# A change to a kernel

A Trainium2 kernel in Tile. Each change is traced through the code before it is run; then its result is given, and at the end why.

## The inputs

From the reference program:

~~~python
D_MODEL = 1024
BATCH = 1
SEQ = 512
DEPTH = 2
HEAD_DIM = 64
N_HEADS = 8
N_KV = 2
HPG = N_HEADS // N_KV
ATTN_W = N_HEADS * HEAD_DIM
KV_W = N_KV * HEAD_DIM
CONV_CH = D_MODEL - ATTN_W
CONV_W = 3
D_MIX = ATTN_W + CONV_CH
CMP_BLOCK = 32
CMP_STRIDE = 16
CMP_HIDDEN = 256
SEL_BLOCK = 64
SEL_TOPN = 16
WINDOW = 512
WIN_QBLOCK = 128
SEL_QCHUNK = 64
D_FF = 2816
N_EXPERTS = 8
TOP_K = 2
D_FF_EXPERT = 1408
N_DENSE = (DEPTH + 1) // 2
N_MOE = DEPTH // 2
ALPHA = (2 * DEPTH) ** 0.25
BETA = (8 * DEPTH) ** -0.25
LN_EPS = 1e-5
NEG = -1e30
FORCE = 1e9
SPLIT_WIDTHS = (ATTN_W, KV_W, KV_W, KV_W, KV_W, KV_W, KV_W, 3 * N_HEADS, CONV_CH, CONV_CH, CONV_CH)
D_IN = sum(SPLIT_WIDTHS)
DEPTH_2 = 1
D_RNN = 1024
RNN_BLOCKS = 8
RNN_BLOCK_W = D_RNN // RNN_BLOCKS
CONV_W_2 = 4
LRU_C = 8.0
HEAD_DIM_2 = 128
D_ATTN = N_HEADS * HEAD_DIM_2
ROT_DIM = HEAD_DIM_2 // 4
ROPE_THETA = 500000.0
DILATED_GROUPS = ((128, 1), (512, 4), (2048, 16))
NEG_INF = -1e30
D_IN_2 = sum(IN_WIDTHS)
def setup_inputs(seed=0):
    out = dict(first_inputs(seed))
    for name, value in second_inputs(seed + 1).items():
        if name != "x":
            out[name + "_2"] = value
    return out
def setup_inputs(seed=0):
    import zlib
    import numpy as np
    out = dict(_drawn_inputs(seed))
    spreads = {}
    factors = {'cmp_pos': 3.45,
     'cmp_b1': 8.0,
     'cmp_b2': 7.091,
     'g_norm_2': 8.0,
     'b_mod_2': 6.474,
     'b_gate_2': 42.957,
     'conv_b_2': 8.0,
     'b_a_2': 64.0,
     'b_x_2': 64.0,
     'g_final_2': 8.01}
    for name, (base, spread) in spreads.items():
        noise = np.random.default_rng([zlib.crc32(name.encode()), seed]).standard_normal(out[name].shape)
        drawn = base * np.exp(spread * noise) if base else spread * noise
        out[name] = jnp.asarray(drawn.astype(out[name].dtype))
    for name, factor in factors.items():
        out[name] = (out[name] * factor).astype(out[name].dtype)
    return out
~~~

## The kernel

This version passes the check below. Parts that the changes do not touch are left out, as marked.

~~~python
import math
from contextlib import ExitStack
import numpy as np
import concourse.bass as bass
import concourse.tile as tile
from concourse import mybir
from concourse._compat import with_exitstack
F32 = mybir.dt.float32
F32R = mybir.dt.float32r
BF16 = mybir.dt.bfloat16
I32 = mybir.dt.int32
U32 = mybir.dt.uint32
AF = mybir.ActivationFunctionType
ALU = mybir.AluOpType
AX = mybir.AxisListType
PSUM = bass.MemoryType.PSUM
DRAM = bass.MemoryType.DRAM
D = 1024
S = 512
NT = S // 128
KT = D // 128
HD = 64
NH = 8
D_FF = 2816
NE = 8
FE = 1408
ALPHA = 4.0 ** 0.25
LN_EPS = 1e-5
RMS_EPS = 1e-6
BIG = 1e30
CAP = 160
SC2 = 128 ** -0.5
C_ID, C_CMP, C_TOK, C_INVF, C_SGN, C_VALID, C_E8, C_MH, C_SPARE, C_PART, C_QUART = (
    0, 128, 256, 260, 261, 262, 263, 271, 272, 274, 275)
N_CONST = 279
def shape_constants():
    p = np.arange(128)
    c = np.zeros((128, N_CONST), np.float32)
    c[:, C_ID:C_ID + 128] = np.eye(128)
    n = np.arange(32)
    for qt in range(NT):
        ok = (16 * n + 31)[None, :] <= (qt * 128 + p)[:, None]
        c[:, C_CMP + 32 * qt:C_CMP + 32 * qt + 32] = np.where(ok, 0.0, BIG)
        c[:, C_TOK + qt] = qt * 128 + p
    inv = 500000.0 ** (-np.arange(0, 32, 2, dtype=np.float32) / np.float32(32))
    c[:, C_INVF] = inv[p % 16]
    c[:, C_SGN] = np.where(p % 32 < 16, -1.0, 1.0)
    c[:, C_VALID] = p >= 31
    c[:, C_E8:C_E8 + 8] = np.arange(8)
    c[:, C_SPARE] = S + p
    c[:, C_SPARE + 1] = S + 128 + p % 32
    c[:, C_PART] = p // 32
    c[:, C_QUART:C_QUART + 4] = p[:, None] // 32 == np.arange(4)
    c[:, C_MH] = -0.5
    d = 384 + p[:, None] - np.arange(512)[None, :]
    m = np.zeros((4, 128, 512), np.float32)
    m[3] = np.arange(512)
    m[2, :, 0:128] = p[:, None] < p[None, :]
    m[2, :, 128:256] = 1 + np.arange(128)
    m[2, :, 256:384] = 129 + np.arange(128) % 32
    m[0] = np.where(d >= 0, 0.0, BIG)
    cnt = ((d >= 0) & (d <= 128)).astype(np.int64) + ((d >= 0) & (d % 4 == 0)) + ((d >= 0) & (d % 16 == 0))
    m[1] = np.where(cnt > 0, -np.log(np.maximum(cnt, 1)), BIG)
    return c, m
class Fill:
    def __init__(self, steps):
        self.steps, self.debt = steps, 0.0
    def run(self, ns):
        self.debt += ns
        while self.debt > 0:
            d = next(self.steps, None)
            if d is None:
                self.debt = 0.0
                return
            self.debt -= d
    def rest(self):
        for _ in self.steps:
            pass
class Net:
    def __init__(self, ctx, tc, a):
        self.tc, self.nc, self.a = tc, tc.nc, a
        self.n = 0
        self.turn, self.acc = 0, ["g", "g", "o", "o"]
        self.sb = ctx.enter_context(tc.tile_pool(name="sb", bufs=1))
        self.ps = ctx.enter_context(tc.tile_pool(name="ps", bufs=1, space=PSUM))
        self.gaps = {"whi": 64, "ms": 64}
        self.top = None
        self.space("hp")
        ctx.callback(lambda: self.top.close())
        self.ring = 0
        self.dr = ctx.enter_context(tc.tile_pool(name="dr", bufs=1, space=DRAM))
        self.bufs = {"raw": 3, "whi": 2, "wlo": 2, "u16": 4, "hT": 1, "tm": 8, "ms": 6,
                     "g": 2, "o": 2, "s": 2, "t": 2, "sm": 24, "st": 6, "h": 4}
    def space(self, name):
        if self.top is not None:
            self.top.close()
        self.top = ExitStack()
        self.hp = self.top.enter_context(self.tc.tile_pool(name=name, bufs=1, reuse_waits="tile"))
    def t(self, shape, dt=F32, tag=None, pool=None, bufs=None):
        if tag in self.gaps:
            before = self.gaps.pop(tag)
            if before:
                self.t([128, before // 4])
        self.n += 1
        name = f"t{self.n}"
        if tag is None:
            return (pool or self.sb).tile(shape, dt, name=name, tag=name, bufs=1)
        return (pool or self.sb).tile(shape, dt, name=name, tag=tag, bufs=bufs or self.bufs[tag])
    def p(self, tag, shape=(128, 512)):
        self.n += 1
        return self.ps.tile(list(shape), F32, name=f"p{self.n}", tag=tag, bufs=self.bufs[tag])
    def bank(self):
        self.turn += 1
        return self.p(self.acc[self.turn % len(self.acc)])
    def setup(self):
        nc, a = self.nc, self.a
        c = self.t([128, N_CONST])
        nc.scalar.dma_start(out=c, in_=a["consts"])
        self.c = c
        self.ident = c[:, C_ID:C_ID + 128]
        self.ones = self.t([128, 128])
        nc.vector.memset(self.ones, 1.0)
    def params(self):
        nc, a = self.nc, self.a
        r1 = self.t([128, 128], tag="tm")
        nc.sync.dma_start(out=r1[0:64], in_=a["cmp_pos"].rearrange("l i (r p) d -> (l i r) (p d)", p=2))
        nc.sync.dma_start(out=r1[64:72], in_=a["cmp_b1"].rearrange("l i (m q) -> (l i m) q", q=128))
        nc.sync.dma_start(out=r1[72:96], in_=a["conv_w"].rearrange("l i (c q) -> (l i c) q", q=128))
        for j in range(2):
            nc.sync.dma_start(out=r1[96:100, 64 * j:64 * j + 64], in_=a["cmp_b2"].rearrange("l i d -> (l i) d"))
        nc.sync.dma_start(out=r1[100:108], in_=a["c_2"].rearrange("o (k q) -> (o k) q", q=128))
        nc.sync.dma_start(out=r1[108:116], in_=a["lam_2"].rearrange("o (k q) -> (o k) q", q=128))
        nc.sync.dma_start(out=r1[116:124], in_=a["conv_b_2"].rearrange("o (k q) -> (o k) q", q=128))
        r2 = self.t([128, 128], tag="tm")
        nc.sync.dma_start(out=r2[0:32], in_=a["conv_w_2"].rearrange("o i (k q) -> (o i k) q", q=128))
        nc.sync.dma_start(out=r2[32:40], in_=a["b_a_2"].rearrange("o k q -> (o k) q"))
        nc.sync.dma_start(out=r2[40:48], in_=a["b_x_2"].rearrange("o k q -> (o k) q"))
        nc.sync.dma_start(out=r2[48:64], in_=a["b_gate_2"].rearrange("o (k q) -> (o k) q", q=128))
        ps = self.p("t")
        nc.tensor.transpose(ps[:, 0:124], r1[0:124], self.ident[0:124, 0:124])
        nc.tensor.transpose(ps[:, 128:192], r2[0:64], self.ident[0:64, 0:64])
        pr = self.t([128, 192])
        nc.vector.tensor_copy(pr[:, 0:124], ps[:, 0:124])
        nc.vector.tensor_copy(pr[:, 128:192], ps[:, 128:192])
        self.pr = pr
        self.hb = self.t([128, 32])
        nc.vector.tensor_scalar(self.hb, pr[:, 160:192], 0.5, None, op0=ALU.mult)
    def decay(self):
        nc, pr = self.nc, self.pr
        lam = pr[:, 108:116]
        w = [self.t([128, 8], tag="sm") for _ in range(6)]
        nc.scalar.activation(w[0], lam, AF.Abs)
        nc.scalar.activation(w[1], w[0], AF.Exp, scale=-1.0)
        nc.vector.tensor_scalar(w[2], w[1], 1.0, None, op0=ALU.add)
        nc.scalar.activation(w[0], w[2], AF.Ln)
        nc.vector.tensor_scalar(w[2], w[2], -1.0, None, op0=ALU.add)
        nc.vector.tensor_scalar(w[3], w[2], 0.0, None, op0=ALU.is_equal)
        nc.vector.tensor_add(w[2], w[2], w[3])
        nc.vector.reciprocal(w[4], w[2])
        nc.vector.tensor_mul(w[0], w[0], w[1])
        nc.vector.tensor_mul(w[0], w[0], w[4])
        nc.vector.tensor_mul(w[3], w[3], w[1])
        nc.vector.tensor_add(w[0], w[0], w[3])
        nc.vector.tensor_scalar(w[5], lam, -1.0, 0.0, op0=ALU.mult, op1=ALU.max)
        nc.vector.tensor_add(w[0], w[0], w[5])
        self.sp8 = self.t([128, 16])
        nc.vector.tensor_scalar(self.sp8[:, 0:8], w[0], 8.0, None, op0=ALU.mult)
        nc.vector.tensor_scalar(self.sp8[:, 8:16], w[0], -8.0, None, op0=ALU.mult)
    def weights(self, shape, dt=F32):
        own = self.ring % 6 < 3
        self.ring += 1
        return self.t(shape, dt, tag="raw", pool=self.sb if own else self.hp)
    def load(self, views, split=True, after=None, ring=False):
        nc = self.nc
        k = views[0].shape[0] // 128
        w = sum(v.shape[1] for v in views)
        raw = self.weights([128, k, w]) if ring else self.t([128, k, w], tag="raw")
        if after is not None:
            nc.gpsimd.tensor_copy(raw[0:1, 0, 0:len(views) * views[0].shape[1]:views[0].shape[1]], after[0:1].broadcast_to([1, len(views)]))
        o = 0
        for v in views:
            nc.sync.dma_start(out=raw[:, :, o:o + v.shape[1]], in_=v.rearrange("(k p) c -> p k c", p=128))
            o += v.shape[1]
        return self.split(raw) if split else raw
    def ahead(self, items):
        nxt = None
        for views in items:
            cur, nxt = nxt, self.load(views)
            if cur is not None:
                yield cur
        yield nxt
    def split(self, raw):
        nc = self.nc
        k, w = raw.shape[1], raw.shape[2]
        hi = self.t([128, k, w], F32R, tag="whi")
        lo = self.t([128, k, w], F32R, tag="wlo")
        step = max(1, k // 2) if k > 1 else 1
        for o in range(0, k, step):
            e = min(k, o + step)
            nc.scalar.activation(hi[:, o:e], raw[:, o:e], AF.Copy)
            nc.vector.tensor_sub(lo[:, o:e], raw[:, o:e], hi[:, o:e].bitcast(F32))
        return hi, lo, raw
    def gemm_t(self, *args, **kw):
        for _ in self.gemm_steps(*args, **kw):
            pass
    def gemm_steps(self, w, x, evac, m0=0, halves=False):
        nc = self.nc
        ws = w if isinstance(w, list) else [w]
        jobs = []
        for hi, lo, _ in ws:
            width = hi.shape[2]
            jobs += [(hi, lo, m * 128, min(width, m * 128 + 128)) for m in range((width + 127) // 128)]
        kt = ws[0][0].shape[1]
        if halves:
            order = [(m, s) for s in ((0, 256), (256, 512)) for m in range(len(jobs))]
        else:
            order = [(m, (0, S)) for m in range(len(jobs))]
        banks = {}
        for m, (n0, n1) in order:
            hi, lo, c0, c1 = jobs[m]
            if m not in banks:
                banks[m] = self.bank()
            ps = banks[m]
            for k in range(kt):
                xh, xl = x(k)
                o = ps[0:c1 - c0, n0:n1]
                nc.tensor.matmul(o, lo[:, k, c0:c1], xh[:, n0:n1], start=k == 0, stop=False)
                nc.tensor.matmul(o, hi[:, k, c0:c1], xl[:, n0:n1], start=False, stop=False)
                nc.tensor.matmul(o, hi[:, k, c0:c1], xh[:, n0:n1], start=False, stop=k == kt - 1)
                if k < kt - 1 or n1 < S:
                    yield 1.265 * (n1 - n0)
            if n1 == S:
                evac(m0 + m, ps)
                yield 1.265 * (n1 - n0)
    def mm_tok(self, o, w, x, t, kk, k0, first, last):
        nc = self.nc
        hi, lo = w[0], w[1]
        ts = slice(t * 128, t * 128 + 128)
        for k in kk:
            xh, xl = x(k0 + k)
            f = first and k == kk[0]
            e = last and k == kk[-1]
            nc.tensor.matmul(o, xl[:, ts], hi[:, k], start=f, stop=False)
            nc.tensor.matmul(o, xh[:, ts], lo[:, k], start=False, stop=False)
            nc.tensor.matmul(o, xh[:, ts], hi[:, k], start=False, stop=e)
    def wide(self, w, x, kt, evac, banks=None):
        for n in range(w.shape[1] // 512):
            pss = [self.bank() for t in range(NT)]
            for k0 in range(0, kt, 4):
                k1 = min(kt, k0 + 4)
                wt = self.load([w[128 * k0:128 * k1, 512 * n:512 * n + 512]])
                for t in range(NT):
                    self.mm_tok(pss[t], wt, x, t, range(k1 - k0), k0, k0 == 0, k1 == kt)
                    if k1 == kt:
                        evac(t, n, pss[t])
            yield n
    def bcast(self, *rows, eng=None, after=None):
        g = self.t([128, len(rows), D], tag="u16")
        if after is not None:
            self.nc.vector.tensor_copy(g[0:1, :, 0:1], after[0:1, 0:2, 0:1])
        for i, row in enumerate(rows):
            (eng or self.nc.gpsimd).dma_start(out=g[:, i], in_=row.partition_broadcast(128))
        return [g[:, i] for i in range(len(rows))]
    def rstd(self, var, eps, scale=1.0):
        nc = self.nc
        v = self.t([128, 2], tag="sm")
        nc.vector.tensor_scalar(v[:, 0:1], var, scale, eps, op0=ALU.mult, op1=ALU.add)
        nc.gpsimd.tensor_tensor(v[:, 1:2], v[:, 0:1], self.c[:, C_MH:C_MH + 1], op=ALU.pow)
        return v[:, 1:2]
    def stats(self, n=4):
        return self.t([128, n, 6], tag="st")
    def ln(self, h, st, g, b):
        nc = self.nc
        mv = self.t([128, 2], tag="sm")
        nc.vector.bn_aggr(mv, st)
        r = self.rstd(mv[:, 1:2], LN_EPS)
        nc.vector.scalar_tensor_tensor(h, h, mv[:, 0:1], g, op0=ALU.subtract, op1=ALU.mult)
        nc.vector.scalar_tensor_tensor(h, h, r, b, op0=ALU.mult, op1=ALU.add)
    def rms_scale(self, h, junk):
        nc = self.nc
        ms = self.t([128, 1], tag="sm")
        nc.scalar.activation(junk, h, AF.Square, accum_out=ms)
        return self.rstd(ms, RMS_EPS, 1.0 / D)
    def bn(self, st, h):
        for c in range(2):
            self.nc.vector.bn_stats(st[:, c], h[:, 512 * c:512 * c + 512])
    def to_t(self, h, t, xt, plain=False):
        nc = self.nc
        ts = slice(t * 128, t * 128 + 128)
        for half in range(2):
            ps = self.p("t", (128, 4, 128))
            for j in range(4):
                k = half * 4 + j
                nc.tensor.transpose(ps[:, j], h[:, k * 128:k * 128 + 128], self.ident)
            kk = slice(half * 4, half * 4 + 4)
            if plain:
                nc.scalar.activation(xt[:, kk, ts], ps, AF.Copy)
            else:
                nc.scalar.activation(xt[:, kk, 0, ts], ps, AF.Copy)
                nc.vector.tensor_sub(xt[:, kk, 1, ts], ps, xt[:, kk, 0, ts].bitcast(F32))
    def new_xt(self):
        xt = self.t([128, KT, 2, S], F32R, tag="hT", pool=self.hp)
        return xt, lambda k: (xt[:, k, 0], xt[:, k, 1])
    def unit(self, n=4):
        return self.t([128, n, 2, S], F32R, tag="u16")
    @staticmethod
    def cat(units):
        return lambda k: (units[k // 4][:, k % 4, 0], units[k // 4][:, k % 4, 1])
    def rows(self, eng, *srcs):
        t = self.t([8 * len(srcs), 128], tag="s5", bufs=4)
        for i, r in enumerate(srcs):
            eng.dma_start(out=t[8 * i:8 * i + 8], in_=r.rearrange("(k q) -> k q", q=128))
        return t
    def columns(self, rows):
        nc = self.nc
        n = rows.shape[0]
        pt = self.p("t")
        nc.tensor.transpose(pt[:, 0:n], rows, self.ident[0:n, 0:n])
        c = self.t([128, n // 8, KT], tag="mc", bufs=1)
        nc.vector.tensor_copy(c, pt[:, 0:n].rearrange("p (r k) -> p r k", k=KT))
        return c
# ... lines 322 to 362 left out
    def ln_in_rest(self):
        nc = self.nc
        g, b = self.bcast(self.a["ln_in_g"], self.a["ln_in_b"], eng=nc.sync)
        for h in self.h:
            nc.vector.tensor_mul(h, h, g)
            nc.vector.tensor_add(h, h, b)
# ... lines 369 to 382 left out
    def compress(self, l, wins, ps, rs):
        nc, a = self.nc, self.a
        for r0 in rs:
            w = self.load([a["cmp_w1"][l, i, 128 * r0:128 * r0 + 512] for i in range(2)], split=False)
            for r in range(r0, r0 + 4):
                for j in range(4):
                    i = j // 2
                    nc.tensor.matmul(ps[32 * j:32 * j + 32], wins[i][:, r, j % 2], w[:, r - r0, 256 * i:256 * i + 256],
                                     start=r == 0, stop=r == 15)
# ... lines 392 to 430 left out
        def ev_c(m, ps):
            k = cu[:, m, 0].rearrange("q (g s) -> q g s", g=2)
            for g in range(2):
                nc.scalar.activation(k[0:64, g], ps[64 * g:64 * g + 64], AF.Copy)
                nc.vector.tensor_copy(k[64:128, g, 0:S - 1], ps[64 * g:64 * g + 64, 1:S])
        self.gemm_t(self.load([w[:, 512:768]]), x, ev_c, halves=True)
        kx = self.t([128, 2, 2, 2, S], F32R, tag="u16")
        def ev_k(m, ps):
            for g in range(2):
                src = ps[64 * g:64 * g + 64]
                for r in range(2):
                    rows = slice(64 * r, 64 * r + 64)
                    nc.scalar.activation(kx[rows, g, 0, m], src, AF.Copy)
                    nc.vector.tensor_sub(kx[rows, g, 1, m], src, kx[rows, g, 0, m].bitcast(F32))
# ... lines 445 to 449 left out
        def ev_q(m, ps):
            for j in range(2):
                hh = 2 * m + j
                src = ps[64 * j:64 * j + 64]
                nc.scalar.activation(qx[0:64, hh], src, AF.Copy, scale=-0.125)
                nc.vector.scalar_tensor_tensor(qx[64:128, hh], src, -0.125, qx[0:64, hh].bitcast(F32), op0=ALU.mult, op1=ALU.subtract)
        wins = self.windows(l, cu)
        hc = self.p("s")[:, 0:256]
        for ch in range(2):
            self.gemm_t(self.load([w[:, 256 * ch:256 * ch + 256]]), x, ev_q, m0=2 * ch)
            if ch == 0 and l == 0:
                self.ln_in_rest()
            self.compress(l, wins, hc, (8 * ch, 8 * ch + 4))
        w2 = self.t([128, 2, 128], tag="w2", bufs=1)
        w2v = self.t([128, 2, 64], tag="s5", bufs=4)
        w2s = a["cmp_w2"][l].rearrange("i (m q) d -> i q m d", q=128)
        for j in range(2):
            nc.sync.dma_start(out=w2[:, :, 64 * j:64 * j + 64], in_=w2s[0])
        nc.sync.dma_start(out=w2v, in_=w2s[1])
        b2v = self.t([1, 64], tag="b2", bufs=1)
        nc.sync.dma_start(out=b2v, in_=a["cmp_b2"][l, 1:2])
        vt = [self.t([128, NT, 128], tag="ms") for _ in range(2)]
        gt = self.t([128, NT, 24], tag="gt", bufs=1)
        wa = [self.load([w[k0:k1, 896:1024], w[k0:k1, 1152:1304]]) for k0, k1 in ((0, 896), (896, 1024))]
        for t in range(NT):
            ps = self.bank()
            self.mm_tok(ps[:, 0:280], wa[0], x, t, range(7), 0, True, False)
            self.mm_tok(ps[:, 0:280], wa[1], x, t, range(1), 7, False, True)
            for b in range(2):
                nc.scalar.activation(vt[b][:, t], ps[:, 128 * b:128 * b + 128], AF.Copy)
            nc.scalar.activation(gt[:, t], ps[:, 256:280], AF.Tanh, scale=0.5)
            if t == 0:
                hid = self.compress_rest(l, hc)
            if t == 2:
                self.compressed_kv(l, hid, w2, w2v, b2v)
        nc.vector.tensor_scalar(gt, gt, 0.5, 0.5, op0=ALU.mult, op1=ALU.add)
        cm = self.t([128, S], tag="ms")
        nc.sync.dma_start(out=cm, in_=a["masks"][0])
        ot = self.unit()
        cv = self.unit()
        self.acc = ["g"]
        fill = Fill(self.conv_steps(l, w, x, cv))
        self.attention(kx, qx, vt, gt, cm, ot, fill)
        fill.rest()
        self.acc = ["g", "g", "o", "o"]
        self.mixed = (a["w_o"][l], self.cat([ot, cv]))
    def attention(self, kx, qx, vt, gt, cm, ot, fill):
        nc, c = self.nc, self.c
        pct = [self.t([128, S], tag="ms") for _ in range(2)]
        gates = gt.rearrange("p t (b h) -> p t b h", b=3)
        def compressed(g):
            sp = self.p("s")
            for h in range(4):
                nc.tensor.matmul(sp[32 * h:32 * h + 32], self.kc[:, g], qx[:, 4 * g + h].bitcast(F32), start=True, stop=True)
            s = self.t([128, S], tag="tm")
            nc.scalar.activation(s, sp, AF.Copy)
            return s
        def softmax(g, s):
            sp = self.p("t", (128, NT, 4, 32))
            for qt in range(NT):
                nc.tensor.transpose(sp[:, qt].rearrange("p h n -> p (h n)"), s[:, 128 * qt:128 * qt + 128], self.ident)
            e = self.t([128, NT, 4, 32], tag="tm")
            st = self.t([128, 3, NT, 4], tag="s5", bufs=4)
            mask = c[:, C_CMP:C_CMP + 128].rearrange("p (t n) -> p t n", t=NT).unsqueeze(2).broadcast_to([128, NT, 4, 32])
            nc.vector.tensor_tensor(e, sp, mask, op=ALU.add)
            nc.vector.tensor_reduce(st[:, 0], e, axis=AX.X, op=ALU.min)
            nc.vector.tensor_tensor(e, st[:, 0].unsqueeze(3).broadcast_to([128, NT, 4, 32]), e, op=ALU.subtract)
            nc.scalar.activation(e, e, AF.Exp)
            nc.vector.tensor_reduce(st[:, 1], e, axis=AX.X, op=ALU.add)
            nc.vector.reciprocal(st[:, 2], st[:, 1])
            nc.vector.tensor_mul(st[:, 2], st[:, 2], gates[:, :, 0, 4 * g:4 * g + 4])
            nc.vector.tensor_scalar(st[:, 2, 0], st[:, 2, 0], c[:, C_VALID:C_VALID + 1], None, op0=ALU.mult)
            nc.vector.tensor_tensor(e, e, st[:, 2].unsqueeze(3).broadcast_to([128, NT, 4, 32]), op=ALU.mult)
            return e
        def turned(g, e):
            pt = self.p("t", (128, NT, 128))
            for qt in range(NT):
                nc.tensor.transpose(pt[:, qt], e[:, qt].rearrange("p h n -> p (h n)"), self.ident)
            nc.scalar.activation(pct[g], pt.rearrange("p t q -> p (t q)"), AF.Copy)
        ss = [compressed(g) for g in range(2)]
        fill.run(1500)
        es = [softmax(g, ss[g]) for g in range(2)]
        fill.run(4000)
        for g in range(2):
            turned(g, es[g])
        items = []
        for pair in range(4):
            items.append((pair, 0, (0, 1), (0, 1)))
            items += [(pair, 1, (b,), (0, 1)) for b in range(2)]
            items += [(pair, qt, (b,), (j,)) for qt in (2, 3) for b in range(2) for j in range(2)]
        live = {}
        pos = {}
        def scores(i):
            pair, qt, bs, js = items[i]
            n = 128 * qt + 128
            g = pair // 2
            qs = slice(128 * qt, n)
            sp = self.p("s", (128, len(js), len(bs), n))
            p = self.t([128, len(js), len(bs), n], tag="tm")
            st = self.t([128, 3, len(bs), len(js)], tag="sm")
            for x, j in enumerate(js):
                hh = 2 * pair + j
                for part in range(2):
                    k = kx[:, g, part, bs[0]:bs[-1] + 1, 0:n]
                    nc.tensor.matmul(sp[:, x], qx[:, hh, qs], k, start=part == 0, stop=part == 1)
            for y in range(len(bs)):
                for x in range(len(js)):
                    nc.vector.tensor_tensor_reduce(out=p[:, x, y], in0=sp[:, x, y], in1=cm[:, 512 - n:512], scale=1.0,
                                                   scalar=3e38, op0=ALU.add, op1=ALU.min, accum_out=st[:, 0, y, x:x + 1])
                    nc.scalar.activation(p[:, x, y], p[:, x, y], AF.Exp, bias=st[:, 0, y, x:x + 1], scale=-1.0, accum_out=st[:, 1, y, x:x + 1])
            nc.vector.reciprocal(st[:, 2], st[:, 1])
            nc.vector.tensor_mul(st[:, 2], st[:, 2], gates[:, qt, 1 + bs[0]:2 + bs[-1], 2 * pair + js[0]:2 * pair + js[-1] + 1])
            for y in range(len(bs)):
                for x in range(len(js)):
                    nc.vector.tensor_scalar(p[:, x, y], p[:, x, y], st[:, 2, y, x:x + 1], None, op0=ALU.mult)
            live[i] = p
        def turn(i):
            pair, qt, bs, js = items[i]
            p = live.pop(i)
            nk = qt + 1
            pt = self.p("t", (128, len(js), len(bs), nk, 128))
            for x in range(len(js)):
                for y in range(len(bs)):
                    for k in range(nk):
                        nc.tensor.transpose(pt[:, x, y, k], p[:, x, y, 128 * k:128 * k + 128], self.ident)
            ts = self.t([128, len(js), len(bs), nk, 128], tag="tm")
            nc.scalar.activation(ts, pt, AF.Copy)
            for x, j in enumerate(js):
                for y, b in enumerate(bs):
                    pos[pair, qt, b, j] = ts[:, x, y]
        def values(i):
            pair, qt, bs, js = items[i]
            if js[-1] == 0:
                return
            g = pair // 2
            if qt == 0:
                self.po = self.p("o")
            o = self.po[:, 128 * qt:128 * qt + 128]
            if bs[0] == 0:
                for j in range(2):
                    hh = (2 * pair + j) % 4
                    nc.tensor.matmul(o[64 * j:64 * j + 64], self.vbd[:, g, 64 * hh:64 * hh + 64], pct[g][:, 128 * qt:128 * qt + 128],
                                     start=True, stop=False)
            for b in bs:
                for k in range(qt + 1):
                    for j in range(2):
                        nc.tensor.matmul(o[64 * j:64 * j + 64], vt[b][:, k, 64 * g:64 * g + 64], pos[pair, qt, b, j][:, k],
                                         start=False, stop=b == 1 and k == qt)
            if qt == NT - 1 and bs[-1] == 1:
                nc.scalar.activation(ot[:, pair, 0], self.po, AF.Copy)
                nc.vector.tensor_sub(ot[:, pair, 1], self.po, ot[:, pair, 0].bitcast(F32))
        for i in range(len(items) + 3):
            if i < len(items):
                scores(i)
                fill.run(600)
            if 0 <= i - 2 < len(items):
                turn(i - 2)
                fill.run(600)
            if i >= 3:
                values(i - 3)
    def conv_steps(self, l, w, x, cv):
        nc, pr = self.nc, self.pr
        for half in range(2):
            us, ys = [], []
            def ev_u(m, ps):
                u = self.t([128, S], tag="tm")
                nc.scalar.activation(u, ps, AF.Copy)
                us.append(u)
            def ev_c(m, ps):
                u = us[m]
                nc.vector.tensor_mul(u, u, ps)
                y = self.t([128, S], tag="tm")
                ct = 2 * half + m
                tap = [pr[:, 72 + (l * 3 + i) * 4 + ct:73 + (l * 3 + i) * 4 + ct] for i in range(3)]
                nc.scalar.activation(y, u, AF.Identity, scale=tap[2])
                for i in range(2):
                    d = 2 - i
                    nc.vector.scalar_tensor_tensor(y[:, d:], u[:, 0:S - d], tap[i], y[:, d:], op0=ALU.mult, op1=ALU.add)
                ys.append(y)
            def ev_b(m, ps):
                y = ys[m]
                ct = 2 * half + m
                nc.vector.tensor_mul(y, y, ps)
                nc.scalar.activation(cv[:, ct, 0], y, AF.Copy)
                nc.vector.tensor_sub(cv[:, ct, 1], y, cv[:, ct, 0].bitcast(F32))
            for base, ev in ((1304, ev_u), (2328, ev_c), (1816, ev_b)):
                o = base + 256 * half
                yield from self.gemm_steps(self.load([w[:, o:o + 256]]), x, ev)
    def out_ln(self, w, x, g_row, b_row, route=False):
        nc = self.nc
        sts = [self.stats(2) for _ in range(NT)]
        if not route:
            g, b = self.bcast(g_row, b_row)
            xt, self.x = self.new_xt()
            self.xt = xt
        before, at = [], []
        def evac(t, n, ps):
            h = self.h[t]
            cs = slice(512 * n, 512 * n + 512)
            nc.vector.scalar_tensor_tensor(h[:, cs], h[:, cs], ALPHA, ps, op0=ALU.mult, op1=ALU.add)
            nc.vector.bn_stats(sts[t][:, n], h[:, cs])
            if not route:
                if n == 1:
                    self.ln(h, sts[t], g, b)
                    self.to_t(h, t, xt)
                return
            if before:
                self.route_turn(*before[-1])
            if t == NT - 1 and n == 1:
                self.route_turn(t, n)
            if n == 1:
                mv = self.t([128, 2], tag="sm")
                nc.vector.bn_aggr(mv, sts[t])
                r = self.rstd(mv[:, 1:2], LN_EPS)
                if t > 0:
                    self.route(t - 1, *at[-1])
                at.append((mv[:, 0:1], r))
            before.append((t, n))
        for _ in self.wide(w, x, KT, evac):
            pass
        if route:
            self.route(NT - 1, *at[-1])
            for t in range(NT):
                self.listed(t)
    def ffn(self, g_row, b_row, mid=None):
        nc, a = self.nc, self.a
        wg, wu, wd = a["ffn_wg"][0], a["ffn_wu"][0], a["ffn_wd"][0]
        x = self.x
        g = b = None
        sts = [self.stats(2) for _ in range(NT)]
        parts = ((0, 4), (4, 8), (8, 11))
        def items():
            for f0 in (0, 1408):
                for c0 in range(f0, f0 + 1408, 256):
                    for w in (wg, wu):
                        yield [w[:, c0:min(c0 + 256, f0 + 1408)]]
                for c0 in range(0, D, 512):
                    for k0, k1 in parts:
                        yield [wd[f0 + 128 * k0:f0 + 128 * k1, c0:c0 + 512]]
        ws = self.ahead(items())
        for half in range(2):
            units = [self.unit(), self.unit(), self.unit()]
            if half == 1:
                g, b = self.bcast(g_row, b_row)
            for ch in range(6):
                gs = []
                def ev_g(m, ps):
                    s = self.t([128, S], tag="tm")
                    nc.scalar.activation(s, ps, AF.Silu)
                    gs.append(s)
                def ev_u(m, ps):
                    s = gs[m]
                    f = 2 * ch + m
                    u = units[f // 4][:, f % 4]
                    nc.vector.tensor_mul(s, s, ps)
                    nc.scalar.activation(u[:, 0], s, AF.Copy)
                    nc.vector.tensor_sub(u[:, 1], s, u[:, 0].bitcast(F32))
                early = half == 0 and ch == 0
                self.gemm_t(next(ws), x, ev_g, halves=early)
                if mid is not None:
                    next(mid, None)
                self.gemm_t(next(ws), x, ev_u, halves=early)
                if mid is not None:
                    next(mid, None)
            act = self.cat(units)
            if half == 1:
                for _ in mid or ():
                    pass
                xt, self.x = self.new_xt()
                self.xt = xt
            for ch in range(2):
                cs = slice(512 * ch, 512 * ch + 512)
                pss = [self.bank() for t in range(NT)]
                for k0, k1 in parts:
                    wt = next(ws)
                    for t in range(NT):
                        self.mm_tok(pss[t], wt, act, t, range(k1 - k0), k0, k0 == 0, k1 == 11)
                        if k1 != 11:
                            continue
                        h = self.h[t]
                        if half == 0:
                            nc.vector.scalar_tensor_tensor(h[:, cs], h[:, cs], ALPHA, pss[t], op0=ALU.mult, op1=ALU.add)
                        else:
                            nc.vector.tensor_add(h[:, cs], h[:, cs], pss[t])
                            nc.vector.bn_stats(sts[t][:, ch], h[:, cs])
                            if ch == 1:
                                self.ln(h, sts[t], g, b)
                                self.to_t(h, t, xt)
    def route_ready(self, g_row, b_row):
        nc, a, c = self.nc, self.a, self.c
        self.hd = self.dr.tile([S, D], F32, name="hd", tag="hd")
        self.zd = self.dr.tile([S, D], F32, name="zd", tag="zd")
        wr = self.t([128, KT, 8], tag="s5", bufs=4)
        nc.sync.dma_start(out=wr, in_=a["moe_router"][0].rearrange("(k p) e -> p k e", p=128))
        ti = self.t([128, S], tag="ms")
        nc.sync.dma_start(out=ti, in_=a["masks"][2])
        self.gbc = gb = self.columns(self.rows(nc.sync, g_row, b_row))
        wb = self.t([128, 2, KT, 8], tag="s5", bufs=4)
        for i in range(2):
            nc.vector.tensor_tensor(wb[:, i], wr, gb[:, i].unsqueeze(2).broadcast_to([128, KT, 8]), op=ALU.mult)
        self.wr = self.t([128, KT, 32], tag="w2", bufs=1)
        nc.vector.memset(self.wr, 0.0)
        nc.vector.tensor_copy(self.wr[:, :, 0:8], wb[:, 0])
        sums = self.t([128, 2, 8], tag="wbs", bufs=1)
        nc.vector.tensor_reduce(sums, wb.rearrange("p i k e -> p i e k"), axis=AX.X, op=ALU.add)
        ps = self.p("t")
        nc.tensor.matmul(ps[:, 0:16], self.ones, sums.rearrange("p i e -> p (i e)"), start=True, stop=True)
        self.wsum = self.t([128, 2, 8], tag="wsum", bufs=1)
        nc.vector.tensor_scalar(self.wsum[:, 0], ps[:, 0:8], -1.0, None, op0=ALU.mult)
        nc.vector.tensor_copy(self.wsum[:, 1], ps[:, 8:16])
        self.four = self.t([128, 8], tag="four", bufs=1)
        nc.vector.tensor_reduce(self.four, self.ident.rearrange("p (j e) -> p e j", j=4)[:, 0:8], axis=AX.X, op=ALU.add)
        self.iota = ti[:, 128:384]
        tri = self.t([128, 2, 128], BF16, tag="s5", bufs=4)
        nc.vector.tensor_copy(tri[:, 0], ti[:, 0:128])
        nc.vector.tensor_copy(tri[:, 1], self.ones)
        self.tri = tri
        tok = self.t([128, NT, 3], BF16, tag="tok", bufs=1)
        nc.vector.tensor_copy(tok[:, :, 2], self.ones[:, 0:NT])
        nc.vector.tensor_scalar(tok[:, :, 1], c[:, C_TOK:C_TOK + NT], c[:, C_TOK:C_TOK + 1], 1.0 / 128, op0=ALU.subtract, op1=ALU.mult)
        nc.vector.tensor_copy(tok[:, :, 0], c[:, C_TOK:C_TOK + 1].broadcast_to([128, NT]))
        self.tok = tok
        self.best = self.t([128, NT, 8], tag="best", bufs=1)
        self.bi = self.t([128, NT, 8], U32, tag="bi", bufs=1)
        self.bf = self.t([128, NT, 2], tag="bf", bufs=1)
        self.oh = self.t([128, 2, NT, 8], tag="oh", bufs=1)
        self.sel = self.t([128, NT, 8], BF16, tag="sel", bufs=1)
        self.pm = self.t([128, NT, 8], tag="pm", bufs=1)
        self.lg = self.t([128, NT, 8], tag="lg", bufs=1)
        self.ohs = self.t([128, NT, 256], BF16, tag="tm")
        self.xr = self.t([128, KT, S], tag="hT", pool=self.hp)
    def route_turn(self, t, ch):
        nc = self.nc
        ps = self.p("t", (128, 4, 128))
        for j in range(4):
            k = 4 * ch + j
            nc.tensor.transpose(ps[:, j], self.h[t][:, 128 * k:128 * k + 128], self.ident)
        nc.scalar.activation(self.xr[:, 4 * ch:4 * ch + 4, 128 * t:128 * t + 128], ps, AF.Copy)
    def route(self, t, mean, r):
        nc, c = self.nc, self.c
        ts = slice(128 * t, 128 * t + 128)
        h, lg = self.h[t], self.lg[:, t]
        pl = self.p("s")
        for i in range(2):
            for j in range(4):
                nc.tensor.matmul(pl[32 * j:32 * j + 32, 0:128], self.wr[:, 4 * i + j], self.xr[:, 4 * i + j, ts], start=i == 0, stop=i == 1)
        lt = self.t([128, 128], tag="s5", bufs=4)
        nc.scalar.activation(lt, pl[:, 0:128], AF.Copy)
        pt = self.p("s")
        nc.tensor.matmul(pt[:, 0:8], lt, self.four, start=True, stop=True)
        nc.vector.scalar_tensor_tensor(lg, self.wsum[:, 0], mean, pt[:, 0:8], op0=ALU.mult, op1=ALU.add)
        nc.vector.scalar_tensor_tensor(lg, lg, r, self.wsum[:, 1], op0=ALU.mult, op1=ALU.add)
        nc.vector.tensor_scalar(h, h, mean, r, op0=ALU.subtract, op1=ALU.mult)
        nc.scalar.dma_start(out=self.zd[ts], in_=h)
        best, bi, bf, oh, sel = [v[:, t] for v in (self.best, self.bi, self.bf, self.oh.rearrange("p r t e -> p t r e"), self.sel)]
        nc.vector.max(best, lg)
        nc.vector.max_index(bi, best, lg)
        nc.vector.tensor_copy(bf, bi[:, 0:2])
        e8 = c[:, C_E8:C_E8 + 8]
        for r in range(2):
            nc.vector.tensor_scalar(oh[:, r], e8, bf[:, r:r + 1], None, op0=ALU.is_equal)
        nc.vector.tensor_add(sel, oh[:, 0], oh[:, 1])
    def listed(self, t):
        nc = self.nc
        pm = self.pm[:, t]
        pp = self.p("s", (128, 2, 8))
        for u in range(t + 1):
            nc.tensor.matmul(pp[:, 0], self.tri[:, 0 if u == t else 1], self.sel[:, u], start=u == 0, stop=u == t)
        nc.vector.scalar_tensor_tensor(pm, pp[:, 0], 1.0, self.sel[:, t], op0=ALU.add, op1=ALU.mult)
        nc.vector.tensor_scalar(self.ohs[:, t], self.iota, pm[:, 0:1], None, op0=ALU.is_equal)
    def gates_moe(self, ix):
        nc = self.nc
        oh, best = self.oh, self.best
        pp = self.p("s", (128, 8))
        for u in range(NT):
            nc.tensor.matmul(pp, self.tri[:, 1], self.sel[:, u], start=u == 0, stop=u == NT - 1)
        d = self.t([128, NT], tag="rt1", bufs=1)
        nc.vector.tensor_sub(d, best[:, :, 1], best[:, :, 0])
        nc.scalar.activation(d, d, AF.Exp)
        gw = self.t([128, 3, NT], tag="gw", bufs=1)
        nc.vector.tensor_scalar(gw[:, 2], d, 1.0, None, op0=ALU.add)
        nc.vector.reciprocal(gw[:, 0], gw[:, 2])
        nc.vector.tensor_scalar(gw[:, 0], gw[:, 0], 1.0 / ALPHA, None, op0=ALU.mult)
        nc.vector.tensor_mul(gw[:, 1], gw[:, 0], d)
        g = [self.t([128, NT, 8], tag="rt", bufs=4) for _ in range(2)]
        for r in range(2):
            nc.vector.tensor_tensor(g[r], oh[:, r], gw[:, r].unsqueeze(2).broadcast_to([128, NT, 8]), op=ALU.mult)
        self.ge = self.t([128, 8, NT], tag="ge", bufs=1)
        gv = self.ge.rearrange("p e t -> p t e")
        nc.vector.tensor_add(gv, g[0], g[1])
        self.gp = self.t([128, 8, NT, 3], BF16, tag="gp", bufs=1)
        left = self.t([128, 8, NT], tag="rt", bufs=4)
        nc.vector.tensor_copy(self.gp[:, :, :, 0], self.ge)
        nc.vector.tensor_sub(left, self.ge, self.gp[:, :, :, 0])
        nc.vector.tensor_copy(self.gp[:, :, :, 1], left)
        nc.vector.tensor_sub(self.gp[:, :, :, 2], left, self.gp[:, :, :, 1])
        most = self.t([128, 1], tag="most", bufs=1)
        nc.vector.tensor_reduce(most, pp, axis=AX.X, op=ALU.max)
        self.most = self.t([128, 1], I32, tag="mosti", bufs=1)
        nc.gpsimd.tensor_copy(self.most, ix[:, 0, 0:1])
        nc.vector.tensor_copy(self.most, most)
    def slots(self, e):
        nc = self.nc
        pi = self.p("t", (128, 2, 3))
        if e == 0:
            ohs = self.ohs
        else:
# ... lines 857 to 927 left out
    def gate_up(self, e, k0, cols, after=None):
        raw = self.weights([128, 2, 2, cols.stop - cols.start])
        if after is not None:
            self.nc.gpsimd.tensor_copy(raw[0:1, 0, :, 0:1], after[0:1, 0, 0:2].unsqueeze(2))
        for j, w in enumerate((self.a["moe_wg"], self.a["moe_wu"])):
            self.nc.sync.dma_start(out=raw[:, :, j], in_=w[0, e, 128 * k0:128 * k0 + 256, cols].rearrange("(k p) c -> p k c", p=128))
        return raw
    def expert(self, e, xin, sl, then, side):
# ... lines 936 to 968 left out
        for ch, (c0, wdt) in enumerate(chunks):
# ... lines 970 to 973 left out
            for k0 in range(0, KT, 4):
                raws = []
                for k1 in (k0, k0 + 2):
                    raw = self.first.pop(0) if self.first else self.gate_up(e, k1, cols)
                    raws.append(raw)
                    hi, lo, _ = self.split(raw.rearrange("p k j c -> p k (j c)"))
# ... lines 980 to 1006 left out
        py = [self.p("g"), self.p("g")]
# ... lines 1008 to 1042 left out
    def combine_early(self, step, after=None):
# ... lines 1044 to 1058 left out
    def add_early(self, t):
        self.nc.vector.tensor_add(self.h[t], self.h[t], self.adt[:, t])
# ... lines 1061 to 1087 left out
    def overflow(self):
        nc, tc, a, c = self.nc, self.tc, self.a, self.c
        nr = 3
        ed = self.dr.tile([NE, 128, 2, NT], F32, name="ed", tag="ed")
# ... lines 1092 to 1098 left out
            def load(j, v):
                k, w = v.shape[0] // 128, v.shape[1]
                t = wts[:, j, 0:k * w].rearrange("p (k c) -> p k c", k=k)
                nc.sync.dma_start(out=t, in_=v.rearrange("(k p) c -> p k c", p=128))
                return t
# ... lines 1104 to 1173 left out
        def rest_of_norm():
            for t, h in enumerate(self.h):
                nc.vector.tensor_mul(h, h, g)
                yield
                nc.vector.tensor_add(h, h, b)
                nc.scalar.dma_start(out=self.hd[128 * t:128 * t + 128], in_=h)
                yield
# ... lines 1181 to 1183 left out
            def then(ch, s):
                if e + 1 < NE and ch == 0:
                    nxt.append(self.slots(e + 1))
                if e == NE - 1:
                    if ch == 0:
                        self.combine_early(0, s)
                    self.combine_early(ch + 1, s)
                if e + 1 < NE and ch == 2:
                    nxt.append(self.expert_in(nxt[0]))
# ... lines 1193 to 1212 left out
    def enter2(self):
        self.xt, self.x = self.new_xt()
        self.un = self.t([128, NT, D], tag="u16")
    def enter2_tile(self, t):
        nc = self.nc
        h, z, f = self.h[t], self.un[:, t % 2], self.un[:, 2 + t % 2].rearrange("p (k s) -> p k s", k=KT)
        r = self.rms_scale(h, z)
        nc.scalar.dma_start(out=self.hd[128 * t:128 * t + 128], in_=h)
        dg = self.t([128, 128], tag="s5", bufs=4)
        nc.vector.tensor_scalar(dg, self.ident, r, None, op0=ALU.mult)
        self.scaled_t(h, t, f, self.mc[:, 1], self.mc[:, 0], 4, dg)
    def mod(self):
        nc, a = self.nc, self.a
        self.decay()
        self.md = self.dr.tile([3, D], F32, name="md", tag="md")
# ... lines 1228 to 1257 left out
        self.ad = self.dr.tile([S + CAP, D], F32, name="ad", tag="ad")
# ... lines 1259 to 1263 left out
    def positions(self):
        nc, a, c = self.nc, self.a, self.c
        self.pd = self.dr.tile([3, 128, S], F32, name="pd", tag="pd")
# ... lines 1267 to 1300 left out
        def gate_weights(pair):
            t = self.t([128, 2, 2, 128], tag="ms")
            for i, name in enumerate(("w_a_2", "w_x_2")):
                nc.gpsimd.dma_start(out=t[:, i], in_=a[name][0, 2 * pair:2 * pair + 2].rearrange("c i j -> i c j"))
            return t
# ... lines 1306 to 1344 left out
        def second(pair, wt, hs):
            def ev_z(m, ps):
                ct = 2 * pair + m
                tz = self.t([128, S], tag="tm")
                nc.scalar.activation(tz, ps, AF.Tanh, scale=0.5)
                nc.vector.scalar_tensor_tensor(tz, tz, 1.0, ps, op0=ALU.add, op1=ALU.mult)
                nc.vector.scalar_tensor_tensor(tz, tz, 0.5, hs[m], op0=ALU.mult, op1=ALU.mult)
                u = yr[ct // 4][:, ct % 4]
                nc.scalar.activation(u[:, 0], tz, AF.Copy)
                nc.vector.tensor_sub(u[:, 1], tz, u[:, 0].bitcast(F32))
            self.gemm_t(wt, x, ev_z)
# ... lines 1356 to 1378 left out
        def ev(which):
            def f(m, ps):
                i = 2 * which + m
                t = self.t([128, S], tag="tm")
                nc.scalar.activation(t, ps, AF.Copy, scale=-SC2 if which == 0 else 1.0)
                nc.scalar.activation(pk[32 * i:32 * i + 32], ps[0:32], AF.Copy, scale=-SC2 if which == 0 else 1.0)
                qf.append(t)
            return f
# ... lines 1387 to 1405 left out
    def attn2(self, parts, vt, lm, pair, fill):
# ... lines 1407 to 1427 left out
        def turn(i):
            m, qt = items[i]
            s = live.pop(i)
            pt = self.p("t", (128, 4, 128))
            for k in range(qt + 1):
                nc.tensor.transpose(pt[:, k], s[:, 128 * k:128 * k + 128], self.ident)
            ts = self.t([128, 4, 128], tag="tm")
            nc.scalar.activation(ts[:, 0:qt + 1], pt[:, 0:qt + 1], AF.Copy)
            turned[i] = ts
        def values(i):
            m, qt = items[i]
            hh = 2 * pair + m
            if qt == 0:
                self.po = self.p("o")
            ts = turned.pop(i)
            for k in range(qt + 1):
                nc.tensor.matmul(self.po[:, 128 * qt:128 * qt + 128], vt[:, k, 128 * hh:128 * hh + 128], ts[:, k], start=k == 0, stop=k == qt)
            if qt == NT - 1:
                of = self.t([128, S], tag="tm")
                nc.vector.tensor_copy(of, self.po)
                outs.append(of)
# ... lines 1449 to 1460 left out
        def ev_z(m, ps):
            hh = 2 * pair + m
            tz = self.t([128, S], tag="tm")
            nc.scalar.activation(tz, ps, AF.Tanh, scale=0.5)
            nc.vector.scalar_tensor_tensor(tz, tz, 1.0, ps, op0=ALU.add, op1=ALU.mult)
            nc.vector.scalar_tensor_tensor(tz, tz, 0.5, outs[m], op0=ALU.mult, op1=ALU.mult)
            u = unit[:, hh % 4]
            nc.scalar.activation(u[:, 0], tz, AF.Copy)
            nc.vector.tensor_sub(u[:, 1], tz, u[:, 0].bitcast(F32))
        o = 5120 + 256 * pair
        self.gemm_t(self.load([w[:, o:o + 256]]), x, ev_z)
    def gates(self, w_gate, x, which, ch, gs):
        nc = self.nc
        def ev_g(m, ps):
            t = self.t([128, S], tag="tm")
            col = 16 + 8 * which + 2 * ch + m
            nc.scalar.activation(t, ps, AF.Tanh, scale=0.5, bias=self.hb[:, col:col + 1])
            nc.vector.tensor_scalar(t, t, 0.5, 0.5, op0=ALU.mult, op1=ALU.add)
            gs.append(t)
        yield from self.gemm_steps(self.load([w_gate[:, 256 * ch:256 * ch + 256]]), x, ev_g)
# ... lines 1481 to 1489 left out
            def ev_y(m, ps):
                nc.vector.tensor_mul(gs[m], gs[m], ps)
                put(2 * ch + m, gs[m])
            self.gemm_t(self.load([w_out[:, 256 * ch:256 * ch + 256]]), y, ev_y)
    def block2(self, out):
# ... lines 1495 to 1514 left out
        mrd = self.dr.tile([D, S], F32, name="mrd", tag="mrd")
        def put_r(m, v):
            nc.gpsimd.dma_start(out=mrd[128 * m:128 * m + 128], in_=v)
# ... lines 1518 to 1540 left out
        def put_a(m, v):
            r = self.t([128, S], tag="tm")
            nc.gpsimd.dma_start(out=r, in_=mrd[128 * m:128 * m + 128])
            nc.vector.tensor_add(v, v, r)
            u = mg[m // 4][:, m % 4]
            nc.scalar.activation(u[:, 0], v, AF.Copy)
            nc.vector.tensor_sub(u[:, 1], v, u[:, 0].bitcast(F32))
# ... lines 1548 to 1573 left out
def program(ctx: ExitStack, tc, a):
    n = Net(ctx, tc, a)
    n.setup()
    n.ln_in()
    n.mixer(0)
    n.out_ln(*n.mixed, a["ln1_g"][0], a["ln1_b"][0])
    n.ffn(a["ln2_g"][0], a["ln2_b"][0], mid=n.mod())
    n.mixer(1)
    n.route_ready(a["ln1_g"][1], a["ln1_b"][1])
    n.out_ln(*n.mixed, a["ln1_g"][1], a["ln1_b"][1], route=True)
    n.moe(a["ln2_g"][1], a["ln2_b"][1], a["ln1_g"][1], a["ln1_b"][1])
    n.block2(a["out"][0])
_INS = ['x', 'ln_in_g', 'ln_in_b', 'w_in', 'cmp_pos', 'cmp_w1', 'cmp_b1', 'cmp_w2', 'cmp_b2', 'conv_w', 'w_o',
# ... lines 1587 to 1589 left out
_OUT = (1, S, D)
def kernel(**inputs):
# ... lines 1592 to 1598 left out
    for name, v in given.items():
        arrays[f"in_{name}_dram"] = v
        a[name] = nc.dram_tensor(f"in_{name}_dram", v.shape, mybir.dt.from_np(v.dtype), kind="ExternalInput").ap()
    a["out"] = nc.dram_tensor("out_0_dram", _OUT, F32, kind="ExternalOutput").ap()
# ... lines 1603 to 1607 left out
~~~

## The check

Each version is built for the chip and then run in the instruction-level simulator with its race detector on. The run must end, and the outputs must be finite and agree with the reference within bounds. A version can fail by a data race, a semaphore race, a deadlock, NaN or inf, wrong values, a read of memory that it has not written, or a refusal by the build. The simulator fills memory that was never written with NaN and refuses most reads of bytes that still belong to an earlier tile. Tile gives a tile its slot at its first write; tiles of one tag take their slots in the order in which the code first writes them, while other ready work may be reordered; a deadlock over slots is found when the kernel is built. The race detector takes semaphore waits and drains, with what follows from them, as order. Queue order serves between TensorE's matmuls and transposes, except in the row-tile case below; on another engine it does not order a compute instruction's write after an earlier compute instruction's read, whatever the distance. It also counts as data races, when nothing orders them, two engines on one PSUM bank and 32-partition quadrant, reads included; two matmuls from different row tiles of one tiling mode into one bank and quadrant; and two Pool instructions in which different Q7 cores both read or both write the same 16 partitions, the cores being counted from each operand's start partition. A wait on an engine's compute instruction covers its earlier compute instructions. Most reads of SBUF or PSUM bytes last written under another tensor's name are refused, padding included.

## Change 1, to the kernel above

~~~diff
--- before.py
+++ after.py
@@ -99,8 +99,7 @@
     def t(self, shape, dt=F32, tag=None, pool=None, bufs=None):
         if tag in self.gaps:
             before = self.gaps.pop(tag)
-            if before:
-                self.t([128, before // 4])
+            self.t([128, before // 4])
         self.n += 1
         name = f"t{self.n}"
         if tag is None:
@@ -653,7 +652,6 @@
                     self.ln(h, sts[t], g, b)
                     self.to_t(h, t, xt)
                 return
-            if before:
                 self.route_turn(*before[-1])
             if t == NT - 1 and n == 1:
                 self.route_turn(t, n)
~~~

### Trace

1. The hunks in order. Hunk 1, in `t`: `if before:` goes, and `self.t([128, before // 4])` moves left by one level, under `before = self.gaps.pop(tag)`. It touches the untagged pad tiles that stand in front of tags `whi` and `ms`. Hunk 2, in `evac` of `out_ln`: the line `if before:` goes, and `self.route_turn(*before[-1])` keeps its sixteen spaces. It touches calls of `route_turn`, and so `self.xr` (tag `hT`, pool `hp`) and PSUM tag `t`.

2. Hunk 1: does any call now make a pad tile that it did not make before? `self.gaps = {"whi": 64, "ms": 64}` is the only printed setting, and both values are 64, so the removed test was always true. The first `whi` call pops 64 and calls `self.t([128, 16])` with tag `None`. `None` is not a key, so the inner call skips the branch, and a second `whi` call finds the key gone. Names and counters advance as before. The hunk changes nothing.

3. Hunk 2: does the file still parse, and to which block does the line belong? The lines now read, by depth: `if not route:` at twelve, `if n == 1:` at sixteen, `self.ln(...)` and `self.to_t(...)` at twenty, `return` at sixteen, `self.route_turn(*before[-1])` at sixteen, `if t == NT - 1 and n == 1:` at twelve. Sixteen is the depth of `return`, so the call is a legal further statement of the `if not route:` block. It stands after `return` and can never run. Python raises no error for unreachable code.

4. Effect with `route=False` (first layer): the block runs `ln` and `to_t` at n == 1 and returns, as before. `before` stays empty there, and `before[-1]` is not evaluated. That half is unaffected.

5. Effect with `route=True` (second layer): the branch is skipped, so the only printed call left in `evac` is `if t == NT - 1 and n == 1: self.route_turn(t, n)`. `wide` goes over n = 0, 1, and within each over t = 0..3 on the last k group. Formerly, call (t, n) turned the preceding pair: (1,0) turned (0,0), (0,1) turned (3,0), (3,1) turned (2,1) and then itself. That made eight turns, filling `self.xr[:, 4*ch:4*ch+4, 128*t:128*t+128]` for every t and ch. Now only (3,1) is turned, which writes `xr[:, 4:8, 384:512]`.

6. Who else writes `self.xr`? `route_ready` creates it with `self.xr = self.t([128, KT, S], tag="hT", pool=self.hp)` and puts nothing in it: its memset is on `self.wr`. Among the printed lines only `nc.scalar.activation(self.xr[...], ps, AF.Copy)` in `route_turn` writes it. The left-out parts come in other methods, none of which runs between `route_ready` and the end of `out_ln` in `program`.

7. First reader, by hand. At n = 1, t = 0 nothing is routed, since `if t > 0` fails, and `at` gets its first pair. At n = 1, t = 1: `self.route(0, *at[-1])`. It issues `nc.tensor.matmul(pl[32 * j:32 * j + 32, 0:128], self.wr[:, 4 * i + j], self.xr[:, 4 * i + j, ts], ...)` with i = 0, j = 0, ts = 0:128. Nothing has written `xr[:, 0, 0:128]`, or any byte of `xr`. At t = 2, `route(1)` reads columns 128:256, equally unwritten. At t = 3, `route_turn(3, 1)` comes first, then `route(2)` reads 256:384, unwritten. The last, `route(3)` after the loop, reads 384:512 of all eight k, of which only k = 4..7 are written.

8. Could those bytes hold something legitimate? The `hT` tag has one buffer, last used by an `xt` under another tensor's name. Most reads of bytes last written under another name are refused, and bytes never written are NaN. Even if the tile's slot were settled only by the late write, k = 0..3 and the other columns would still not be `xr` data. No schedule supplies them, because no instruction producing them exists.

9. Remaining places: no waits belonged to the removed call beyond those that Tile derives, and PSUM tag `t` simply sees fewer users. No other new operand or shape appears.

10. Weighing: hunk 1 is neutral. Hunk 2 leaves seven of the eight transposes of `h` into `xr` unissued, while every `route` still reads `xr`. The fault is certain and lies ahead of any numeric comparison. How a build treats a tile read before its first write is not shown; a refusal at build is a smaller possibility. The forecast is a refused read of memory that holds no data of that tile.

Verdict before the run: it reads memory that it has not written, or goes out of bounds (chance of passing: 2 in 100).

### Result

The version read memory that it had not written, or went out of bounds.

~~~text
RuntimeError: Attempt to read data for sbuf tensor t1067_7361 (id: 714) accessed memory that's potentially conflicting with
  - t675_4799 (line 107, id: 467)
~~~

## Why change 1 failed

Another version passed the same check. Against the failing version:

~~~diff
--- before.py
+++ after.py
@@ -98,8 +98,7 @@
         self.hp = self.top.enter_context(self.tc.tile_pool(name=name, bufs=1, reuse_waits="tile"))
     def t(self, shape, dt=F32, tag=None, pool=None, bufs=None):
         if tag in self.gaps:
-            before = self.gaps.pop(tag)
-            self.t([128, before // 4])
+            self.t([128, self.gaps.pop(tag) // 4])
         self.n += 1
         name = f"t{self.n}"
         if tag is None:
@@ -652,6 +651,7 @@
                     self.ln(h, sts[t], g, b)
                     self.to_t(h, t, xt)
                 return
+            if before:
                 self.route_turn(*before[-1])
             if t == NT - 1 and n == 1:
                 self.route_turn(t, n)
~~~

`self.route_turn(*before[-1])` lost its `if before:` but kept its indent. It now stands after `return` inside `if not route:` and never runs. In the routed layer only `if t == NT - 1 and n == 1:` still turns a tile, so one of eight (t, n) pairs is turned: `xr[:, 4:8, 384:512]`. `route` still multiplies all eight k of `self.xr` for every t. At n = 1, t = 1 the call `self.route(t - 1, *at[-1])` reads `self.xr[:, 4 * i + j, ts]` for ts 0:128, which no printed instruction writes.

The message reports a read for t1067_7361 of bytes that still belong to t675_4799. It does not name the code variables. Likely t1067 is `self.xr` and t675 an earlier `xt`, since both take tag `hT` with one buffer. The deciding rule, from the stated check: most reads of bytes still owned by an earlier tile are refused, and this one was.

In the repair, the hunk restoring `if before:` cures this, because it restores the seven missing writes and so does more than quiet the check. The `gaps` hunk is inert, since it makes the same pop and the same `self.t` call in one line. By the code a chip would be harmed (not run): the router's logits would be formed mostly from leftover bytes instead of from `h`, whatever those bytes held.

The trace in hindsight. The forecast was right. Step 5 decided it: seven of eight turns vanish while step 7's reads remain. Recounted, the numbers hold: eight calls of `evac`, formerly seven turns of the preceding pair plus one of the last, now only (3,1), covering k 4 to 7 and columns 384 to 512. Step 10's eight transposes are eight turns of four `nc.tensor.transpose` calls each. Step 8's "last used by an `xt`" rests partly on left-out lines of `mixer`; the message fits it but does not say which variable either tile is. The result settles the doubt of step 10: the build gave a program, and the simulator refused the read.

To carry over. When a guard is deleted but the guarded line keeps its indent, work out which block now owns that line. If it falls behind a `return`, list which later reads depended on the writes it made.
